# A change to a kernel

A Trainium2 kernel in Tile. Each change is traced through the code before it is run; then its result is given, and at the end why.

## The inputs

From the reference program:

~~~python
D_MODEL = 2048
BATCH = 1
SEQ = 256
DEPTH = 2
DEC_BATCH = 8
DEC_SEQ = 8
PAST_LEN = 2048
PAGE_SIZE = 128
EPS = 1e-6
GLA_WIDTH = D_MODEL // 2
GLA_HEADS = 4
GLA_DV = GLA_WIDTH // GLA_HEADS
GLA_DK = GLA_DV // 2
GLA_LOWRANK = 16
GK_NORM = 16.0
GLA_CHUNK = 64
POOL_WIDTH = D_MODEL - GLA_WIDTH
POOL_WINDOWS = (2, 4, 8, 16)
POOL_GROUPS = 4
POOL_GC = POOL_WIDTH // POOL_GROUPS
POOL_BUF = 15
D_FF = ((8 * D_MODEL // 3 + 255) // 256) * 256
Q_END = GLA_HEADS * GLA_DK
K_END = Q_END + GLA_HEADS * GLA_DK
V_END = K_END + GLA_WIDTH
G_END = V_END + GLA_WIDTH
GK_END = G_END + GLA_LOWRANK
IN_WIDTH = GK_END + POOL_WIDTH
kernel_name = "hymba_gla_pool_decoder_step"
_first_inputs = setup_inputs
_narrow_inputs = setup_inputs
~~~

The reference program's inputs, by name, type and shape:

~~~text
x_prompt: float32 [1, 256, 2048]
x_sample: float32 [8, 8, 2048]
state_gla: float32 [2, 8, 4, 128, 256]
state_pool: float32 [2, 8, 15, 1024]
norm_mix: float32 [2, 2048]
w_in: float32 [2, 2048, 4112]
w_gk_up: float32 [2, 16, 512]
b_gk: float32 [2, 512]
gla_norm: float32 [2, 256]
w_pool: float32 [2, 4, 256, 256]
pool_scale: float32 [2, 1024]
w_out: float32 [2, 2048, 2048]
norm_ffn: float32 [2, 2048]
w_gate: float32 [2, 2048, 5632]
w_up: float32 [2, 2048, 5632]
w_down: float32 [2, 5632, 2048]
norm_final: float32 [2048]
~~~

## The kernel

This version passes the check below. Parts that the changes do not touch are left out, as marked.

~~~python
import collections
from contextlib import ExitStack
import numpy as np
import concourse.bass as bass
import concourse.tile as tile
from concourse import mybir
F32 = mybir.dt.float32
F32R = mybir.dt.float32r
U8 = mybir.dt.uint8
AF = mybir.ActivationFunctionType
ALU = mybir.AluOpType
PSUM = bass.MemoryType.PSUM
P = 128
D_MODEL = 2048
NP = 256
NB, NS = 8, 8
T = NP + NB * NS
DEPTH = 2
EPS = 1e-6
H, DK, DV = 4, 128, 256
GW = 1024
LR = 16
GKN = 16.0
WINDOWS = (2, 4, 8, 16)
BUF = 15
D_FF = 5632
Q_END, K_END, V_END, G_END = 512, 1024, 2048, 3072
GK_END = G_END + LR
KT = D_MODEL // P
NFP = D_FF // 256
LEVELS = (1, 2, 4, 8, 16)
V_MIX, V_FFN, V_BGK, V_GN, V_PS = 0, 16, 32, 36, 38
V_LAYER = 46
V_FIN = DEPTH * V_LAYER
V_N = V_FIN + 16
IN_ORDER = (
# ... lines 37 to 39 left out
IN_BASE = {"k": Q_END, "q": 0, "u": GK_END, "v": K_END, "g": V_END}
FGROUPS = [(0, 1)] + [tuple(range(2 + 4 * i, 6 + 4 * i)) for i in range(5)]
RAW_BUFS, HL_BUFS = 4, 3
LOAD_AHEAD, SPLIT_AHEAD = 5, 2
WARM = 12
BESIDE = 260
class Unit:
    def __init__(self, src, nk, mm, evac=None, start=None):
        self.src, self.nk, self.mm, self.evac, self.start = src, nk, mm, evac, start
        self.raw = self.hl = None
        self.before_load = self.before_split = self.load = self.split = None
class Decoder:
    def __init__(self, tc, ctx, a):
        self.tc, self.nc, self.a = tc, tc.nc, a
        nc = self.nc
        pool = lambda name, bufs, **k: ctx.enter_context(tc.tile_pool(name=name, bufs=bufs, **k))
# ... lines 56 to 59 left out
        self.nrm = pool("nrm", 1)
# ... lines 61 to 63 left out
        self.vecs = const.tile([P, V_N], F32, name="vecs")
        nc.sync.dma_start(out=self.vecs, in_=a["vecs"])
        self.xT = self.act.tile([P, KT, T], F32, name="xT")
        self.xh = self.act.tile([P, KT, T], F32R, name="xh")
        self.xl = self.act.tile([P, KT, T], F32R, name="xl")
        self.ident = const.tile([P, P], F32, name="ident")
        self.ones = const.tile([P, P], F32, name="ones")
        self.masks = const.tile([P, 5 * 128 + 256], U8, name="masks")
        small = const.tile([P, 8], F32, name="small")
        self.sel4, self.warm, self.eps = small[:, 0:4], small[:, 4:5], small[:, 5:6]
        self.low, self.sign = small[:, 6:7], small[:, 7:8]
        self.wcnt = const.tile([P, 4, 16], F32, name="wcnt")
        self.sc = self.keep.tile([P, H, 384], F32, name="sc")
        self.scs = self.keep.tile([64, H, 64], F32, name="scs")
        self.q8 = self.keep.tile([P, H, 4, 2, 32], F32, name="q8")
# ... lines 79 to 82 left out
        self.gens = []
# ... lines 84 to 86 left out
    def smt(self, name):
        return self.sm.tile([P, 512], F32, tag="sm", name=name)
    def vec(self, l, base, i):
        c = base if l is None else l * V_LAYER + base
        return self.vecs[:, c + i : c + i + 1]
    def split(self, hi, lo, src, scale=None):
        nc = self.nc
        if scale is None:
            nc.scalar.copy(hi, src)
            nc.vector.tensor_tensor(lo, src, hi.bitcast(F32), ALU.subtract)
        else:
            nc.scalar.activation(hi, src, AF.Copy, scale=scale)
            nc.vector.scalar_tensor_tensor(lo, src, scale, hi.bitcast(F32), ALU.mult, ALU.subtract)
    def split2(self, his, los, srcs, scales=(None, None)):
        nc = self.nc
        for hi, x, s in zip(his, srcs, scales):
            if s is None:
                nc.scalar.copy(hi, x)
            else:
                nc.scalar.activation(hi, x, AF.Copy, scale=s)
        for hi, lo, x, s in zip(his, los, srcs, scales):
            if s is None:
                nc.vector.tensor_tensor(lo, x, hi.bitcast(F32), ALU.subtract)
            else:
                nc.vector.scalar_tensor_tensor(lo, x, s, hi.bitcast(F32), ALU.mult, ALU.subtract)
    def rsqrt(self, out, src, scale):
        nc = self.nc
        h, t, y = (self.nrm.tile([P, T], F32, tag="rs_" + n, name="rs_" + n) for n in "hty")
        nc.scalar.activation(t, src, AF.Ln, scale=scale, bias=self.eps)
        nc.scalar.activation(y, t, AF.Exp, scale=-0.5)
        nc.vector.tensor_scalar(h, src, -0.5 * scale, -0.5 * EPS, ALU.mult, ALU.add)
        nc.vector.tensor_tensor(t, y, y, ALU.mult)
        nc.vector.tensor_tensor(t, t, h, ALU.mult)
        nc.vector.scalar_tensor_tensor(out, t, 1.5, y, ALU.add, ALU.mult)
    def mm3(self, ps, hl, k, j, xh, xl, first, last):
        nc = self.nc
        wh = hl[:, 0, k * 256 + j * 128 : k * 256 + j * 128 + 128]
        wl = hl[:, 1, k * 256 + j * 128 : k * 256 + j * 128 + 128]
        nc.tensor.matmul(ps, wh, xh, start=first, stop=False)
        nc.tensor.matmul(ps, wh, xl, start=False, stop=False)
        nc.tensor.matmul(ps, wl, xh, start=False, stop=last)
    def pair_units(self, srcs, order, rhs, evac, nk=4):
        box = {}
        units = []
        for n, i in enumerate(order):
            def mm(hl, n=n, i=i):
                if n == 0:
                    box["ps"] = [self.acc.tile([P, 512], F32, tag="acc", name="acc") for _ in range(2)]
                for j in range(2):
                    for k in range(nk):
                        xh, xl = rhs(i * nk + k)
                        self.mm3(box["ps"][j][:, :T], hl, k, j, xh, xl,
                                 n == 0 and k == 0, n == len(order) - 1 and k == nk - 1)
                        self.beside()
            ev = (lambda: evac([t[:, :T] for t in box["ps"]])) if n == len(order) - 1 else None
            units.append(Unit(srcs[i], nk, mm, ev))
        return units
    def load(self, u):
        if u.before_load:
            u.before_load()
        u.raw = self.wp.tile([P, 1024], F32, tag="raw", name="raw", bufs=RAW_BUFS)
        if u.load:
            u.load(u)
        else:
            self.nc.sync.dma_start(out=u.raw[:, : u.nk * 256], in_=u.src)
    def split_unit(self, u):
        if u.before_split:
            u.before_split()
        n = u.nk * 256
        u.hl = self.wp.tile([P, 2, 1024], F32R, tag="hl", name="hl", bufs=HL_BUFS)
        if u.split:
            u.split(u)
        else:
            self.split(u.hl[:, 0, :n], u.hl[:, 1, :n], u.raw[:, :n])
    def run(self):
        us = self.units
        nl = ns = 0
        for i, u in enumerate(us):
            while nl < min(len(us), i + 1 + LOAD_AHEAD) and nl - ns < RAW_BUFS:
                self.load(us[nl])
                nl += 1
            while ns < min(len(us), i + 1 + SPLIT_AHEAD):
                if ns == nl:
                    self.load(us[nl])
                    nl += 1
                self.split_unit(us[ns])
                ns += 1
            if u.start:
# ... lines 175 to 179 left out
            if u.evac:
                self.later.append(u.evac)
            self.step()
        self.finish(self.later)
    def add_small(self, ns, f):
        self.small.append((ns, f))
    def beside(self):
        if not self.small:
            self.credit = 0
            return
        self.credit = min(self.credit, 0) + BESIDE
        while self.small and self.credit > 0:
            ns, f = self.small.popleft()
            self.credit -= ns
            f()
    def placed(self):
        while self.small:
            yield
    def step(self):
        for g in list(self.gens):
            try:
                next(g)
            except StopIteration:
                self.gens.remove(g)
    def add_square(self, m, x):
        nc = self.nc
        if m == 0:
            self.sq_acc = self.nrm.tile([P, T], F32, tag="sqa", name="sqa")
            nc.scalar.activation(self.sq_acc, x, AF.Square)
        else:
            s = self.nrm.tile([P, T], F32, tag="sq", name="sq", bufs=2)
            nc.scalar.activation(s, x, AF.Square)
            nc.gpsimd.tensor_tensor(self.sq_acc, self.sq_acc, s, ALU.add)
    def make_r(self):
        yield
        ps = self.smt("ps_r")
        self.nc.tensor.matmul(ps[:, :T], self.ones, self.sq_acc, start=True, stop=True)
        self.r = self.nrm.tile([P, T], F32, tag="r", name="r", bufs=2)
        yield
        self.rsqrt(self.r, ps[:, :T], 1.0 / D_MODEL)
    def new_x(self, ms, l, base):
        xs = [self.xT[:, m, :] for m in ms]
        self.split2([self.xh[:, m, :] for m in ms], [self.xl[:, m, :] for m in ms], xs,
                    [self.vec(l, base, m) for m in ms])
        for m, x in zip(ms, xs):
            self.add_square(m, x)
        if ms[1] == KT - 1:
            self.gens.append(self.make_r())
    def add_x(self, ms, ps):
        for m, p in zip(ms, ps):
            self.nc.vector.tensor_tensor(self.xT[:, m, :], self.xT[:, m, :], p, ALU.add)
    def mixer_units(self, l):
        nc, a = self.nc, self.a
        st = self.st = {"l": l, "q": 0, "P": False, "dh": {}, "o": {}, "turned": 0, "head": 0, "gate": 0}
        def rhs(k):
            return self.xh[:, k, :], self.xl[:, k, :]
        units = []
        for n, (kind, i) in enumerate(IN_ORDER):
            ev = getattr(self, "ev_" + kind)
            us = self.pair_units([a["w_in"][l, n, kq] for kq in range(4)], range(4), rhs,
                                 lambda ps, ev=ev, i=i: ev(ps, i))
            if (kind, i) == ("v", 0):
                us[3:3] = self.pool_units(l, 0)
                us[2:2] = self.pool_units(l, 1)
            if (kind, i) == ("v", 1):
                us[0].start = self.open_late
            if kind == "u" and i < 2:
                us[2:2] = self.pool_units(l, i + 2)
            units += us
        units[:8] = [u for ab in zip(units[:4], units[4:8]) for u in ab]
        units[0].start = self.open_early
        units[7].start = lambda: self.gens.append(self.gk_gen(l))
        order = [[2, 3, 0, 1]] * 8
        outs = [
            self.pair_units([a["w_out"][l, m, kq] for kq in range(4)], order[m], self.mix_rhs,
                            lambda ps, m=m: self.ev_out(ps, m))
            for m in range(8)
        ]
        units += outs[0][:2] + outs[1][:2] + outs[0][2:] + outs[1][2:]
        for us in outs[2:]:
            units += us
        outs[2][0].start = self.close_late
        return units
    def mix_rhs(self, k):
        st = self.st
        if k < 8:
            return st["oh"][:, k, :], st["ol"][:, k, :]
        return st["ph"][:, k - 8, :], st["pl"][:, k - 8, :]
    def open_early(self):
        st = self.st
        self.es = ExitStack()
        self.early = self.es.enter_context(self.tc.tile_pool(name="early", bufs=1))
        st["qk"] = self.ffb.tile([P, 8, T], F32, tag="ah", name="qk")
        st["PX"] = self.ffb.tile([P, 8, T], F32, tag="al", name="PX")
        st["kdt"] = self.keep.tile([P, 2, 512], F32, tag="kdt", name="kdt")
        st["kqt"] = self.keep.tile([P, 2, 512], F32R, tag="kqt", name="kqt")
        st["e8"] = self.keep.tile([P, H, 8], F32, tag="e8", name="e8")
    def open_late(self):
        self.es.close()
        self.es = ExitStack()
        self.late = self.es.enter_context(self.tc.tile_pool(name="late", bufs=1))
        st = self.st
        st["oh"] = self.ffb.tile([P, 8, T], F32R, tag="ah", name="oh")
        st["ol"] = self.ffb.tile([P, 8, T], F32R, tag="al", name="ol")
    def close_late(self):
        self.es.close()
    def ev_k(self, ps, i):
        for j in range(2):
            self.nc.vector.tensor_tensor(self.st["qk"][:, 4 + 2 * i + j, :], ps[j], self.r, ALU.mult)
    def ev_q(self, ps, i):
        for j in range(2):
            self.nc.vector.scalar_tensor_tensor(
                self.st["qk"][:, 2 * i + j, :], ps[j], DK ** -0.5, self.r, ALU.mult, ALU.mult)
        if i == 1:
            self.gens.append(self.level_gen())
    def gk_gen(self, l):
        nc, st = self.nc, self.st
        buf = self.early.tile([P, H * T], F32, tag="K", name="gkbuf", bufs=2)
        raw = buf[:, 0:256].rearrange("p (k c) -> p k c", c=LR)
        nc.sync.dma_start(out=raw, in_=self.a["w_gk"][l])
        wgu, lr, part = buf[:, 256:768], buf[:, 768 : 768 + T], buf[:, 0:T]
        for g in range(4):
            nc.sync.dma_start(out=wgu[32 * g : 32 * g + 32, :], in_=self.a["w_gk_up"][l])
        w = self.early.tile([P, 640], F32, tag="Q", name="gkw", bufs=2)[:, :512].rearrange(
            "p (k c) -> p k c", c=32)
        g16 = self.vecs[:, l * V_LAYER + V_MIX : l * V_LAYER + V_MIX + KT][:, :, None].to_broadcast([P, KT, LR])
        for i in range(2):
            nc.vector.tensor_tensor(w[:, :, LR * i : LR * i + LR], raw, g16, ALU.mult)
        u = self.early.tile([P, H * T], F32R, tag="K", name="gku", bufs=2)
        uh, ul = u[:, 0:512], u[:, 512:1024]
        yield
        ps = self.smt("ps_gk")[:, :T]
        for k in range(KT):
            c = 32 * (k % 4)
            nc.tensor.matmul(ps[c : c + 32, :], w[:, k, :], self.xT[:, k, :], start=(k < 4), stop=(k >= KT - 4))
        self.split(uh, ul, wgu)
        yield
        m = self.early.tile([P, 640], F32R, tag="Q", name="gkm", bufs=2)[:, :T]
        nc.vector.tensor_tensor(lr, ps, self.r, ALU.mult)
        nc.scalar.copy(m, lr)
        nc.vector.tensor_scalar(part, lr, self.low, None, ALU.mult)
        nc.vector.scalar_tensor_tensor(m, m.bitcast(F32), self.sign, part, ALU.mult, ALU.add)
        yield
        P4, X4 = st["PX"][:, 0:4, :], st["PX"][:, 4:8, :]
        zs = []
        for h in range(H):
            z = self.smt("ps_z")
            nc.tensor.matmul(z[:, :T], uh[:, h * 128 : (h + 1) * 128], m, start=True, stop=False)
            nc.tensor.matmul(z[:, :T], ul[:, h * 128 : (h + 1) * 128], m, start=False, stop=True)
            zs.append(z)
        yield
        for h in range(H):
            b = self.vec(l, V_BGK, h)
            nc.scalar.activation(X4[:, h, :], zs[h][:, :T], AF.Abs, bias=b)
            nc.vector.tensor_scalar(P4[:, h, :], zs[h][:, :T], b, 0.0, ALU.add, ALU.min)
        nc.scalar.activation(X4, X4, AF.Exp, scale=-1.0)
        nc.scalar.activation(X4, X4, AF.Ln, bias=1.0)
        nc.vector.tensor_tensor(P4, P4, X4, ALU.subtract)
        nc.gpsimd.memset(X4, 0.0)
        st["P"] = True
    def level_gen(self):
        nc, st = self.nc, self.st
        early = self.early
        while not st["P"]:
            yield
        q4, k4 = st["qk"][:, 0:4, :], st["qk"][:, 4:8, :]
        P4, X4 = st["PX"][:, 0:4, :], st["PX"][:, 4:8, :]
        Dp = early.tile([P, 2, H, 32], F32, tag="Dp", name="Dp")
        Ds = early.tile([64, H, 32], F32, tag="Ds", name="Ds")
        nc.gpsimd.memset(Dp, 0.0)
        nc.gpsimd.memset(Ds, 0.0)
        def halves(t, s, n):
            return t[:, :, 0:n].rearrange("p h (g two s) -> p h g two s", two=2, s=s)
        def blocks(K, Q, w, nb):
            pp, pq = self.smt("ps_lp"), self.smt("ps_ls")
            for h in range(H):
                for b in range(nb):
                    o = pp[32 * (b % 4) : 32 * (b % 4) + 32, (b // 4 * H + h) * w : (b // 4 * H + h + 1) * w] \
                        if b < 8 else pq[32 * (b - 8) : 32 * (b - 8) + 32, h * w : (h + 1) * w]
                    nc.tensor.matmul(o, K[:, h, 32 * b : 32 * b + 32], Q[:, h, w * b : w * b + w],
                                     start=True, stop=True)
            return pp, pq
        pp, pq = blocks(k4, q4, 32, 10)
        yield
        dm = self.masks[:, 640:896]
        flat = lambda t: t.rearrange("p t h c -> p (t h c)") if len(t.shape) == 4 else t.rearrange("p h c -> p (h c)")
        nc.vector.copy_predicated(flat(Dp), dm, pp[:, :256])
        nc.vector.copy_predicated(flat(Ds), dm[:64, :128], pq[:64, :128])
        pend = None
        for li, s in enumerate((1, 2, 4, 8, 16, 32, 64, 128)):
            n = T if s <= 4 else NP
            nh = n // 2
            Pv, Xv = halves(P4, s, n), halves(X4, s, n)
            qv, kv = halves(q4, s, n), halves(k4, s, n)
            Q = early.tile([P, 640], F32, tag="Q", name="Q", bufs=2)[:, : H * nh].rearrange("p (h c) -> p h c", h=H)
            Qv = Q.rearrange("p h (g s) -> p h g s", s=s)
            nc.scalar.activation(Qv, Pv[:, :, :, 1, :], AF.Exp, scale=1.0 / GKN)
            if s == 1:
                K = k4
            elif s < 32:
                K = early.tile([P, H * T], F32, tag="K", name="K", bufs=2)[:, : H * n].rearrange(
                    "p (h c) -> p h c", h=H)
                nc.scalar.activation(K, X4[:, :, 0:n], AF.Exp, scale=1.0 / GKN)
            else:
                K = early.tile([P, H * T], F32, tag="K", name="K", bufs=2)[:, : H * nh].rearrange(
                    "p (h c) -> p h c", h=H)
                nc.scalar.activation(K.rearrange("p h (g s) -> p h g s", s=s), Xv[:, :, :, 0, :],
                                     AF.Exp, scale=1.0 / GKN)
            nc.vector.tensor_tensor(Qv, Qv, qv[:, :, :, 1, :], ALU.mult)
            if s > 1 and s < 32:
                nc.vector.tensor_tensor(K, K, k4[:, :, 0:n], ALU.mult)
            elif s >= 32:
                Kv = K.rearrange("p h (g s) -> p h g s", s=s)
                nc.vector.tensor_tensor(Kv, Kv, kv[:, :, :, 0, :], ALU.mult)
            yield
            shape = [P, H, n // (2 * s), s]
            nc.vector.tensor_tensor(Xv[:, :, :, 0, :], Xv[:, :, :, 0, :],
                                    Pv[:, :, :, 1, s - 1 : s].to_broadcast(shape), ALU.add)
            nc.vector.tensor_tensor(Pv[:, :, :, 1, :], Pv[:, :, :, 1, :],
                                    Pv[:, :, :, 0, s - 1 : s].to_broadcast(shape), ALU.add)
            if s == 4:
                e8 = early.tile([P, 640], F32, tag="Q", name="e8q", bufs=2)[:, :256].rearrange("p (h c) -> p h c", h=H)
                nc.scalar.activation(e8, P4[:, :, NP:T], AF.Exp, scale=1.0 / GKN)
                nc.scalar.copy(st["e8"], e8[:, :, 7::8])
                for qd in range(2):
                    c = slice(32 * qd, 32 * qd + 32)
                    part = lambda t: t[:, :, c].rearrange("p h (j t) -> p h j t", j=4)
                    nc.vector.tensor_tensor(self.q8[:, :, :, qd, 8 * qd : 8 * qd + 8], part(e8),
                                            part(q4[:, :, NP:T]), ALU.mult)
                self.gens.append(self.kd_sample())
            yield
            if pend:
                pend()
            if s <= 16:
                pp, pq = blocks(K, Q, 16, n // 32)
                def pend(s=s, li=li, pp=pp, pq=pq):
                    sel = lambda t: flat(t).rearrange("p (g two s) -> p g two s", two=2, s=s)[:, :, 1, :]
                    mk = self.masks[:, 128 * li : 128 * li + 128]
                    v = lambda t: t.rearrange("p (g s) -> p g s", s=s)
                    nc.vector.copy_predicated(sel(Dp), v(mk), v(pp[:, :128]))
                    if s <= 4:
                        nc.vector.copy_predicated(sel(Ds), v(mk[:64, :64]), v(pq[:64, :64]))
            elif s == 32:
                ps = self.smt("ps_32")
                for h in range(H):
                    for b in range(4):
                        o = 64 * (b % 2)
                        c = (b // 2 * H + h) * 32
                        nc.tensor.matmul(ps[o : o + 32, c : c + 32], K[:, h, 32 * b : 32 * b + 32],
                                         Q[:, h, 32 * b : 32 * b + 32], start=True, stop=True)
                def pend(ps=ps):
                    for o in (0, 64):
                        self.put(o, 32, o + 32, ps[o : o + 32, :256].rearrange("p (t h c) -> p t h c", t=2, h=H))
            elif s == 64:
                ps = self.smt("ps_64")
                for h in range(H):
                    for b in range(2):
                        c = (b * H + h) * 64
                        nc.tensor.matmul(ps[0:64, c : c + 64], K[:, h, 64 * b : 64 * b + 64],
                                         Q[:, h, 64 * b : 64 * b + 64], start=True, stop=True)
                def pend(ps=ps):
                    self.put(0, 64, 64, ps[0:64, :].rearrange("p (t h c) -> p t h c", t=2, h=H))
            else:
                ps = self.smt("ps_128")
                for h in range(H):
                    nc.tensor.matmul(ps[:, 128 * h : 128 * h + 128], K[:, h, :], Q[:, h, :], start=True, stop=True)
                def pend(ps=ps):
                    nc.scalar.copy(self.sc[:, :, 128:256], ps.rearrange("p (h c) -> p h c", h=H))
        kd = early.tile([P, H * T], F32, tag="K", name="kd", bufs=2)[:, : H * NP].rearrange(
            "p (h c) -> p h c", h=H)
        nc.scalar.activation(kd, X4[:, :, 0:NP], AF.Exp, scale=1.0 / GKN)
        nc.vector.tensor_tensor(kd, kd, k4[:, :, 0:NP], ALU.mult)
        yield
        pend()
        yield
        yield
        for b4 in range(4):
            self.put(32 * b4, 32, 32 * b4, Dp[32 * b4 : 32 * b4 + 32], nc.gpsimd.tensor_copy)
        for b in range(2):
            nc.gpsimd.tensor_copy(self.scs[32 * b : 32 * b + 32, :, 32 * b : 32 * b + 32], Ds[32 * b : 32 * b + 32])
        pss = []
        for t in range(2):
            ps = self.smt("ps_kd")
            for h in range(H):
                nc.tensor.transpose(ps[:, 128 * h : 128 * h + 128], kd[:, h, 128 * t : 128 * t + 128], self.ident)
            pss.append(ps)
        yield
        for t in range(2):
            nc.scalar.copy(st["kdt"][:, t, :], pss[t])
        st["levels"] = True
    def put(self, p0, w, c0, src, copy=None):
        full = self.sc[p0 : p0 + w]
        for t in range(2):
            (copy or self.nc.scalar.copy)(full[:, :, 256 * t + c0 : 256 * t + c0 + w], src[:, t])
    def kd_sample(self):
        nc, st = self.nc, self.st
        early = self.early
        k4, X4 = st["qk"][:, 4:8, NP:T], st["PX"][:, 4:8, NP:T]
        kd = early.tile([P, 640], F32, tag="Q", name="kds", bufs=2)[:, :256].rearrange("p (h c) -> p h c", h=H)
        kq = early.tile([P, H * T], F32, tag="K", name="kq", bufs=2)[:, :1024].rearrange(
            "p (h b a t) -> p h b a t", h=H, b=8, a=4)
        nc.scalar.activation(kd, X4, AF.Exp, scale=1.0 / GKN)
        nc.vector.tensor_tensor(kd, kd, k4, ALU.mult)
        self.stack(kd.rearrange("p h (b t) -> p h b t", t=8), kq, (0, 2), (1, 3))
        for _ in range(3):
            yield
        pss = []
        for qd in range(2):
            ps = self.smt("ps_kq")
            for h in range(H):
                nc.tensor.transpose(ps[:, 128 * h : 128 * h + 128],
                                    kq[:, h, 4 * qd : 4 * qd + 4].rearrange("p b a t -> p (b a t)"), self.ident)
            pss.append(ps)
        yield
        for qd in range(2):
            nc.scalar.copy(st["kqt"][:, qd, :], pss[qd])
    def stack(self, x, out, his, los):
        nc = self.nc
        hi = self.nrm.tile([P, 4, 8, 8], F32R, tag="sthi", name="sthi")
        n = x.shape[1]
        hv = hi[:, :n]
        nc.scalar.copy(hv, x)
        for i in his:
            nc.gpsimd.tensor_copy(out[:, :, :, i, :], hv.bitcast(F32))
        for i in los:
            nc.vector.tensor_tensor(out[:, :, :, i, :], x, hv.bitcast(F32), ALU.subtract)
    def ev_u(self, ps, i):
        nc, st = self.nc, self.st
        early, l = self.early, st["l"]
        n = BUF + NP
        EP = early.tile([P, 2, n], F32, tag="EP", name="EP")
        ES = early.tile([P, 2, NB, BUF + NS], F32, tag="ES", name="ES")
        stg = early.tile([P, 2, NB, BUF], F32, tag="stg", name="stg")
        nc.sync.dma_start(out=stg, in_=self.a["bufT"][l, :, 2 * i : 2 * i + 2])
        nc.gpsimd.memset(EP[:, :, 0:BUF], 0.0)
        for j in range(2):
            nc.vector.tensor_tensor(EP[:, j, BUF:], ps[j][:, :NP], self.r[:, :NP], ALU.mult)
            nc.vector.tensor_tensor(ES[:, j, :, BUF:], ps[j][:, NP:].rearrange("p (b t) -> p b t", t=NS),
                                    self.r[:, NP:].rearrange("p (b t) -> p b t", t=NS), ALU.mult)
        nc.scalar.copy(ES[:, :, :, 0:BUF], stg)
        self.gens.append(self.pool_gen(l, i, EP, ES))
    def pool_gen(self, l, i, EP, ES):
        nc, st = self.nc, self.st
        early = self.early
        w = WINDOWS[i]
        np_, ns_ = BUF + NP, BUF + NS
        cp, cs, off = EP, ES.rearrange("p c b t -> p (c b) t"), 0
        s = 1
        bufs = []
        while s < w:
            lo = BUF - (w - 2 * s)
            ap = early.tile([P, 2, np_], F32, tag="AP", name="AP", bufs=2)
            as_ = early.tile([P, 2 * NB, ns_], F32, tag="AS", name="AS", bufs=2)
            nc.vector.tensor_tensor(ap[:, :, lo:], cp[:, :, lo:], cp[:, :, lo - s : np_ - s], ALU.add)
            nc.vector.tensor_tensor(as_[:, :, lo:], cs[:, :, lo:], cs[:, :, lo - s : ns_ - s], ALU.add)
            cp, cs = ap, as_
            s *= 2
            if s < w and s < 8:
                yield
        nc.vector.tensor_tensor(cp[:, :, BUF : BUF + 16], cp[:, :, BUF : BUF + 16],
                                self.wcnt[:, i : i + 1, :].to_broadcast([P, 2, 16]), ALU.mult)
        so = early.tile([P, 2, NB + 1, BUF], F32, tag="so", name="so")
        nc.scalar.copy(so[:, :, 0:NB, :], ES[:, :, :, NS:])
        nc.scalar.copy(so[:, :, NB, :], EP[:, :, NP:])
        yield
        nc.sync.dma_start(out=self.a["pool_out"][l, i], in_=so)
        if w <= 4:
            yield
        d = early.tile([P, 640], F32, tag="Q", name="d", bufs=2).rearrange("p (c t) -> p c t", c=2)
        nc.vector.scalar_tensor_tensor(d[:, :, 0:NP], cp[:, :, BUF:], 1.0 / w, EP[:, :, BUF:], ALU.mult, ALU.subtract)
        for j in range(2):
            nc.vector.scalar_tensor_tensor(
                d[:, j, NP:].rearrange("p (b t) -> p b t", t=NS), cs[:, NB * j : NB * j + NB, BUF:], 1.0 / w,
                ES[:, j, :, BUF:], ALU.mult, ALU.subtract)
        dh = early.tile([P, 2, T], F32R, tag="dh", name="dh")
        dl = early.tile([P, 2, T], F32R, tag="dl", name="dl")
        self.split(dh, dl, d)
        st["dh"][i] = (dh, dl)
    def pool_units(self, l, i):
        st = self.st
        def rhs(k):
            dh, dl = st["dh"][i]
            return dh[:, k, :], dl[:, k, :]
        def evac(ps):
            if i == 3:
                st["ph"] = self.ffb.tile([P, 8, T], F32R, tag="ah", name="ph")
                st["pl"] = self.ffb.tile([P, 8, T], F32R, tag="al", name="pl")
            ms = (2 * i, 2 * i + 1)
            self.split2([st["ph"][:, m, :] for m in ms], [st["pl"][:, m, :] for m in ms], ps,
                        [self.vec(l, V_PS, m) for m in ms])
        return self.pair_units([self.a["w_pool"][l, i]], [0], rhs, evac, nk=2)
    def ev_v(self, ps, h):
        late = self.late
        vT = late.tile([P, 2, T], F32, tag="vT", name="vT", bufs=2)
        for j in range(2):
            self.nc.vector.tensor_tensor(vT[:, j, :], ps[j], self.r, ALU.mult)
        self.gens.append(self.head_gen(h, vT))
    def load_state(self, l, h, qd):
        s = self.late.tile([P, 4, DV], F32, tag="S", name="S", bufs=2)
        self.nc.sync.dma_start(out=s, in_=self.a["s0"][l, h, :, 4 * qd : 4 * qd + 4])
        self.st.setdefault("S", {}).setdefault(h, []).append(s)
    def head_gen(self, h, vT):
        nc, st, late = self.nc, self.st, self.late
        l = st["l"]
        a = self.a
        while st["turned"] != h:
            yield
        vq = late.tile([P, 2, 8, 4, 8], F32, tag="vq", name="vq")
        self.stack(vT[:, :, NP:].rearrange("p c (b t) -> p c b t", t=8), vq, (0, 1), (2, 3))
        yield
        while st["head"] != h:
            yield
        if h == 0:
            self.load_state(l, 0, 0)
        self.load_state(l, h, 1)
        S = st["S"].pop(h)
        p1, p2, p3 = self.smt("ps_vt"), self.smt("ps_vs"), self.smt("ps_vq")
        turn = lambda o, x: self.add_small(110, lambda: nc.tensor.transpose(o, x, self.ident))
        for c in range(2):
            for t in range(2):
                o = 256 * t + 128 * c
                turn(p1[:, o : o + 128], vT[:, c, 128 * t : 128 * t + 128])
        for c in range(2):
            turn(p2[:64, 128 * c : 128 * c + 128], vT[:, c, NP:])
        for c in range(2):
            for t in range(2):
# ... lines 606 to 609 left out
        st["turned"] += 1
        while not st.get("levels"):
            yield
        vt = late.tile([P, 2, DV], F32, tag="vt", name="vt")
        vs = late.tile([64, DV], F32, tag="vs", name="vs")
        vqt = late.tile([P, 4, 2, DV], F32R, tag="vqt", name="vqt")
        nc.scalar.copy(vs, p2[:64, :DV])
        nc.scalar.copy(vt.rearrange("p t v -> p (t v)"), p1)
        for b4 in range(4):
            nc.scalar.activation(vqt[:, b4].rearrange("p t v -> p (t v)"), p3, AF.Copy,
                                 scale=self.sel4[:, b4 : b4 + 1])
        while h >= 2 and st["gate"] <= h - 2:
            yield
        yield
        def state_mm(qd):
            pss = []
            for half in range(2):
                pz = self.smt("ps_sn")
                self.add_small(230, lambda pz=pz, half=half: nc.tensor.matmul(
                    pz, st["kqt"][:, qd, 128 * h : 128 * h + 128],
                    vqt[:, 2 * half : 2 * half + 2, qd, :], start=True, stop=True))
                pss.append(pz)
            return pss
        def state_out(qd, pss):
            for b4 in range(4):
                b = 4 * qd + b4
                nc.vector.scalar_tensor_tensor(
                    S[qd][:, b4, :], S[qd][:, b4, :], st["e8"][:, h, b : b + 1],
                    pss[b4 // 2][:, 256 * (b4 % 2) : 256 * (b4 % 2) + 256], ALU.mult, ALU.add)
            nc.sync.dma_start(out=a["s_sample"][l, h, :, 4 * qd : 4 * qd + 4], in_=S[qd])
        rows = self.ident.rearrange("p (j q t) -> p q j t", j=4, q=4)[:, 0:2]
        os_ = self.smt("ps_os")[:, :DV]
        def seq4(qd):
            for j in range(4):
                nc.tensor.matmul(os_[32 * j : 32 * j + 32, :], self.q8[:, h, j, qd, :], S[qd][:, j, :],
                                 start=(qd == 0), stop=(qd == 1))
        def out_mm(c):
            po = self.smt("ps_o")
            vc = slice(128 * c, 128 * c + 128)
            self.add_small(450, lambda: nc.tensor.matmul(
                po[:, :NP], vt[:, 0, vc], self.sc[:, h, 0:256], start=True, stop=False))
            self.add_small(220, lambda: nc.tensor.matmul(
                po[:, 128:NP], vt[:, 1, vc], self.sc[:, h, 256:384], start=False, stop=True))
            return po
        def out_mm2(c, po):
            vc = slice(128 * c, 128 * c + 128)
            self.add_small(220, lambda: nc.tensor.matmul(
                po[:, NP:T], vs[:, vc], self.scs[:, h, :], start=True, stop=False))
            self.add_small(220, lambda: nc.tensor.matmul(po[:, NP:T], qs[:, vc], rows, start=False, stop=True))
        def out(c, po):
            nc.scalar.activation(o[:, c, :], po[:, :T], AF.Copy, scale=self.vec(l, V_GN, c))
            nc.scalar.activation(sq[c], po[:, :T], AF.Square)
        pos = [out_mm(0), out_mm(1)]
        for qd in range(2):
            self.add_small(430, lambda qd=qd: seq4(qd))
        yield
        yield from self.placed()
        qs = late.tile([P, DV], F32, tag="qs", name="qs")
        nc.scalar.copy(qs, os_)
        pss = state_mm(0)
        for c in range(2):
# ... lines 671 to 673 left out
        o = late.tile([P, 2, T], F32, tag="o", name="o", bufs=2)
        sq = [self.nrm.tile([P, T], F32, tag="sq", name="osq", bufs=2) for _ in range(2)]
        for c in range(2):
            out(c, pos[c])
        nc.gpsimd.tensor_tensor(sq[0], sq[0], sq[1], ALU.add)
        state_out(0, pss)
        pss = state_mm(1)
# ... lines 681 to 693 left out
        sp = late.tile([P, DV], F32, tag="qs", name="sp")
        nc.scalar.copy(sp, pS[:, :DV])
        nc.sync.dma_start(out=a["s_prompt"][l, h], in_=sp)
        ro = self.nrm.tile([P, T], F32, tag="sqa", name="ro")
# ... lines 698 to 702 left out
    def ev_g(self, ps, h):
        nc, late = self.nc, self.late
        ts = []
        for j in range(2):
            t = late.tile([P, T], F32, tag="gt", name="gt", bufs=2)
            nc.vector.tensor_tensor(t, ps[j], self.r, ALU.mult)
            ts.append(t)
        for t in ts:
            nc.scalar.activation(t, t, AF.Silu)
        self.gens.append(self.gate_gen(ts, h))
    def gate_gen(self, ts, h):
        st = self.st
        while h not in st["o"]:
            yield
        for j, t in enumerate(ts):
            self.nc.gpsimd.tensor_tensor(t, t, st["o"][h][:, j, :], ALU.mult)
        st["gate"] += 1
        yield
        m = 2 * h
        self.split2([st["oh"][:, m + j, :] for j in range(2)], [st["ol"][:, m + j, :] for j in range(2)], ts)
    def ev_out(self, ps, m2):
        l = self.st["l"]
        ms = (2 * m2, 2 * m2 + 1)
        self.add_x(ms, ps)
        self.new_x(ms, l, V_FFN)
    def ffn_units(self, l):
        a = self.a
        units = []
        def rhs(k):
            return self.xh[:, k, :], self.xl[:, k, :]
        groups = [dict(pairs=g, n=2 * len(g), tiles=None) for g in FGROUPS]
        def gate_up(gi, pi):
# ... lines 735 to 737 left out
            def ev_gate(ps):
                box["s"] = []
                for j in range(2):
                    t = self.ffp.tile([P, T], F32, tag="ft", name="ft", bufs=4)
                    self.nc.vector.tensor_tensor(t, ps[j], self.r, ALU.mult)
                    box["s"].append(t)
                for t in box["s"]:
                    self.nc.scalar.activation(t, t, AF.Silu)
                    self.nc.gpsimd.tensor_tensor(t, t, self.r, ALU.mult)
            def ev_up(ps):
                if g["tiles"] is None:
                    g["tiles"] = (self.ffb.tile([P, 8, T], F32R, tag="ah", name="ah"),
                                  self.ffb.tile([P, 8, T], F32R, tag="al", name="al"))
                ah, al = g["tiles"]
                for j in range(2):
                    t = box["s"][j]
                    self.nc.vector.tensor_tensor(t, t, ps[j], ALU.mult)
                self.split2([ah[:, 2 * pi + j, :] for j in range(2)], [al[:, 2 * pi + j, :] for j in range(2)],
                            box["s"])
# ... lines 757 to 764 left out
            def arhs(k):
                return g["tiles"][0][:, k, :], g["tiles"][1][:, k, :]
            def evac(ps, m2):
                ms = (2 * m2, 2 * m2 + 1)
                if last:
                    self.out_x(ms, ps, l)
                else:
                    self.add_x(ms, ps)
# ... lines 773 to 788 left out
    def open_ffn(self):
        self.es = ExitStack()
        self.ffp = self.es.enter_context(self.tc.tile_pool(name="ffp", bufs=1))
    def close_ffn(self):
        self.es.close()
    def out_x(self, ms, ps, l):
# ... lines 795 to 798 left out
        for m, p in zip(ms, ps):
# ... lines 800 to 803 left out
            else:
                s = self.nrm.tile([P, T], F32, tag="sq", name="sq", bufs=2)
# ... lines 806 to 812 left out
        us = self.units
        u0 = us[0]
        u0.load, u0.split = self.first_load, self.first_split
# ... lines 816 to 818 left out
        us[8].before_load = self.load_constants
# ... lines 820 to 826 left out
    def load_x(self, m, n):
        self.nc.sync.dma_start(out=self.xT[:, m : m + n, :], in_=self.a["xT"][:, m : m + n, :])
    def split_x(self, m0, n):
        for m in range(m0, m0 + n):
            self.split(self.xh[:, m, :], self.xl[:, m, :], self.xT[:, m, :], self.vec(0, V_MIX, m))
    def first_load(self, u):
        self.load_x(0, 2)
        self.nc.sync.dma_start(out=u.raw[:, :512], in_=u.src[:, :512])
        self.load_x(2, 2)
        self.nc.sync.dma_start(out=u.raw[:, 512:], in_=u.src[:, 512:])
    def first_split(self, u):
        for i in range(2):
            c = slice(512 * i, 512 * i + 512)
            self.split(u.hl[:, 0, c], u.hl[:, 1, c], u.raw[:, c])
            self.split_x(2 * i, 2)
    def load_constants(self):
        nc, a = self.nc, self.a
        nc.sync.dma_start(out=self.ident, in_=a["ident"])
        nc.sync.dma_start(out=self.wcnt, in_=a["wcnt"])
        nc.sync.dma_start(out=self.sel4, in_=a["sel4"])
        mf = self.early.tile([P, H * T], F32, tag="K", name="mf", bufs=2)[:, :896]
        nc.sync.dma_start(out=mf, in_=a["masks"])
        self.mf = mf
    def first_squares(self):
        nc = self.nc
        q = [self.ffb.tile([P, 8, T], F32, tag=t, name="q" + t) for t in ("ah", "al")]
        add = lambda a, b: nc.vector.tensor_tensor(a, a, b, ALU.add)
# ... lines 854 to 865 left out
        self.sq_acc = self.nrm.tile([P, T], F32, tag="sqa", name="sqa")
# ... lines 867 to 874 left out
    def _layer(self, l):
        units = self.mixer_units(l)
        st = self.st
        u0 = units[0].start
        def begin():
            self.st = st
            if u0:
                u0()
        units[0].start = begin
        return units + self.ffn_units(l)
    def finish(self, evacs):
# ... lines 886 to 894 left out
        rs = self.nrm.tile([P, T], F32, tag="r", name="fin_r", bufs=2)
# ... lines 896 to 903 left out
def decoder_kernel(tc, a):
    with ExitStack() as ctx:
        d = Decoder(tc, ctx, a)
        with tc.manual_schedule():
            d.build()
def _pairs(w, cols):
    L, K, _ = w.shape
    b = np.stack([w[:, :, c : c + 256] for c in cols], axis=1)
    return np.ascontiguousarray(
        b.reshape(L, len(cols), K // 512, 4, P, 256).transpose(0, 1, 2, 4, 3, 5)).reshape(
            L, len(cols), K // 512, P, 1024)
def _cols(v):
    return v.reshape(-1, P).T
def _constants():
    masks = np.zeros((P, 5 * 128 + 256), np.float32)
# ... lines 919 to 929 left out
_OUTS = {
# ... lines 931 to 935 left out
def kernel(**inputs):
# ... lines 937 to 967 left out
    for name, arr in arrays.items():
        ins[f"in_{name}"] = arr
        args[name] = nc.dram_tensor(f"in_{name}", arr.shape, mybir.dt.from_np(arr.dtype), kind="ExternalInput").ap()
    for name, shape in _OUTS.items():
        args[name] = nc.dram_tensor(f"out_{name}", shape, F32, kind="ExternalOutput").ap()
# ... lines 973 to 983 left out
~~~

## The check

Each version is built for the chip and then run in the instruction-level simulator with its race detector on. The run must end, and the outputs must be finite and agree with the reference within bounds. A version can fail by a data race, a semaphore race, a deadlock, NaN or inf, wrong values, a read of memory that it has not written, or a refusal by the build. The simulator fills memory that was never written with NaN and refuses most reads of bytes that still belong to an earlier tile. Tile gives a tile its slot at its first write; tiles of one tag take their slots in the order in which the code first writes them, while other ready work may be reordered; a deadlock over slots is found when the kernel is built.

## Change 1, to the kernel above

~~~diff
--- before.py
+++ after.py
@@ -240,7 +240,7 @@
                                  lambda ps, ev=ev, i=i: ev(ps, i))
             if (kind, i) == ("v", 0):
                 us[3:3] = self.pool_units(l, 0)
-                us[2:2] = self.pool_units(l, 1)
+                us[1:1] = self.pool_units(l, 1)
             if (kind, i) == ("v", 1):
                 us[0].start = self.open_late
             if kind == "u" and i < 2:
@@ -290,8 +290,7 @@
         for j in range(2):
             self.nc.vector.scalar_tensor_tensor(
                 self.st["qk"][:, 2 * i + j, :], ps[j], DK ** -0.5, self.r, ALU.mult, ALU.mult)
-        if i == 1:
-            self.gens.append(self.level_gen())
+        self.st["q"] += 1
     def gk_gen(self, l):
         nc, st = self.nc, self.st
         buf = self.early.tile([P, H * T], F32, tag="K", name="gkbuf", bufs=2)
@@ -337,6 +336,7 @@
         nc.vector.tensor_tensor(P4, P4, X4, ALU.subtract)
         nc.gpsimd.memset(X4, 0.0)
         st["P"] = True
+        self.gens.append(self.level_gen())
     def level_gen(self):
         nc, st = self.nc, self.st
         early = self.early
@@ -359,59 +359,57 @@
                     nc.tensor.matmul(o, K[:, h, 32 * b : 32 * b + 32], Q[:, h, w * b : w * b + w],
                                      start=True, stop=True)
             return pp, pq
-        pp, pq = blocks(k4, q4, 32, 10)
-        yield
-        dm = self.masks[:, 640:896]
-        flat = lambda t: t.rearrange("p t h c -> p (t h c)") if len(t.shape) == 4 else t.rearrange("p h c -> p (h c)")
-        nc.vector.copy_predicated(flat(Dp), dm, pp[:, :256])
-        nc.vector.copy_predicated(flat(Ds), dm[:64, :128], pq[:64, :128])
-        pend = None
-        for li, s in enumerate((1, 2, 4, 8, 16, 32, 64, 128)):
+        def factors(s):
             n = T if s <= 4 else NP
             nh = n // 2
             Pv, Xv = halves(P4, s, n), halves(X4, s, n)
-            qv, kv = halves(q4, s, n), halves(k4, s, n)
             Q = early.tile([P, 640], F32, tag="Q", name="Q", bufs=2)[:, : H * nh].rearrange("p (h c) -> p h c", h=H)
-            Qv = Q.rearrange("p h (g s) -> p h g s", s=s)
-            nc.scalar.activation(Qv, Pv[:, :, :, 1, :], AF.Exp, scale=1.0 / GKN)
-            if s == 1:
-                K = k4
-            elif s < 32:
-                K = early.tile([P, H * T], F32, tag="K", name="K", bufs=2)[:, : H * n].rearrange(
+            nc.scalar.activation(Q.rearrange("p h (g s) -> p h g s", s=s), Pv[:, :, :, 1, :], AF.Exp, scale=1.0 / GKN)
+            K = Kv = None
+            if s > 1:
+                w = n if s < 32 else nh
+                K = early.tile([P, H * T], F32, tag="K", name="K", bufs=2)[:, : H * w].rearrange(
                     "p (h c) -> p h c", h=H)
-                nc.scalar.activation(K, X4[:, :, 0:n], AF.Exp, scale=1.0 / GKN)
-            else:
-                K = early.tile([P, H * T], F32, tag="K", name="K", bufs=2)[:, : H * nh].rearrange(
-                    "p (h c) -> p h c", h=H)
-                nc.scalar.activation(K.rearrange("p h (g s) -> p h g s", s=s), Xv[:, :, :, 0, :],
-                                     AF.Exp, scale=1.0 / GKN)
-            nc.vector.tensor_tensor(Qv, Qv, qv[:, :, :, 1, :], ALU.mult)
-            if s > 1 and s < 32:
-                nc.vector.tensor_tensor(K, K, k4[:, :, 0:n], ALU.mult)
-            elif s >= 32:
-                Kv = K.rearrange("p h (g s) -> p h g s", s=s)
-                nc.vector.tensor_tensor(Kv, Kv, kv[:, :, :, 0, :], ALU.mult)
-            yield
+                Kv = halves(K, s, n)[:, :, :, 0, :] if s < 32 else K.rearrange("p h (g s) -> p h g s", s=s)
+                if s < 32:
+                    nc.scalar.activation(K, X4[:, :, 0:n], AF.Exp, scale=1.0 / GKN)
+                else:
+                    nc.scalar.activation(Kv, Xv[:, :, :, 0, :], AF.Exp, scale=1.0 / GKN)
             shape = [P, H, n // (2 * s), s]
             nc.vector.tensor_tensor(Xv[:, :, :, 0, :], Xv[:, :, :, 0, :],
                                     Pv[:, :, :, 1, s - 1 : s].to_broadcast(shape), ALU.add)
-            nc.vector.tensor_tensor(Pv[:, :, :, 1, :], Pv[:, :, :, 1, :],
-                                    Pv[:, :, :, 0, s - 1 : s].to_broadcast(shape), ALU.add)
-            if s == 4:
-                e8 = early.tile([P, 640], F32, tag="Q", name="e8q", bufs=2)[:, :256].rearrange("p (h c) -> p h c", h=H)
-                nc.scalar.activation(e8, P4[:, :, NP:T], AF.Exp, scale=1.0 / GKN)
-                nc.scalar.copy(st["e8"], e8[:, :, 7::8])
-                for qd in range(2):
-                    c = slice(32 * qd, 32 * qd + 32)
-                    part = lambda t: t[:, :, c].rearrange("p h (j t) -> p h j t", j=4)
-                    nc.vector.tensor_tensor(self.q8[:, :, :, qd, 8 * qd : 8 * qd + 8], part(e8),
-                                            part(q4[:, :, NP:T]), ALU.mult)
-                self.gens.append(self.kd_sample())
-            yield
-            if pend:
-                pend()
+            if s < 128:
+                nc.vector.tensor_tensor(Pv[:, :, :, 1, :], Pv[:, :, :, 1, :],
+                                        Pv[:, :, :, 0, s - 1 : s].to_broadcast(shape), ALU.add)
+            return Q, K, Kv
+        def scaled(s, Q, K, Kv):
+            n = T if s <= 4 else NP
+            Qv = Q.rearrange("p h (g s) -> p h g s", s=s)
+            nc.vector.tensor_tensor(Qv, Qv, halves(q4, s, n)[:, :, :, 1, :], ALU.mult)
+            if s > 1:
+                nc.vector.tensor_tensor(Kv, Kv, halves(k4, s, n)[:, :, :, 0, :], ALU.mult)
+        levels = (1, 2, 4, 8, 16, 32, 64, 128)
+        ready = {1: factors(1)}
+        yield
+        ready[2] = factors(2)
+        while st["q"] < 2:
+            yield
+        pp, pq = blocks(k4, q4, 32, 10)
+        dm = self.masks[:, 640:896]
+        flat = lambda t: t.rearrange("p t h c -> p (t h c)") if len(t.shape) == 4 else t.rearrange("p h c -> p (h c)")
+        def diagonal(pp=pp, pq=pq):
+            nc.vector.copy_predicated(flat(Dp), dm, pp[:, :256])
+            nc.vector.copy_predicated(flat(Ds), dm[:64, :128], pq[:64, :128])
+        pend = diagonal
+        for li, s in enumerate(levels):
+            Q, K, Kv = ready.pop(s)
+            scaled(s, Q, K, Kv)
+            if s == 1:
+                K = k4
+            yield
+            pend()
             if s <= 16:
-                pp, pq = blocks(K, Q, 16, n // 32)
+                pp, pq = blocks(K, Q, 16, (T if s <= 4 else NP) // 32)
                 def pend(s=s, li=li, pp=pp, pq=pq):
                     sel = lambda t: flat(t).rearrange("p (g two s) -> p g two s", two=2, s=s)[:, :, 1, :]
                     mk = self.masks[:, 128 * li : 128 * li + 128]
@@ -419,6 +417,8 @@
                     nc.vector.copy_predicated(sel(Dp), v(mk), v(pp[:, :128]))
                     if s <= 4:
                         nc.vector.copy_predicated(sel(Ds), v(mk[:64, :64]), v(pq[:64, :64]))
+                if s == 8:
+                    ready[16] = factors(16)
             elif s == 32:
                 ps = self.smt("ps_32")
                 for h in range(H):
@@ -445,6 +445,23 @@
                     nc.tensor.matmul(ps[:, 128 * h : 128 * h + 128], K[:, h, :], Q[:, h, :], start=True, stop=True)
                 def pend(ps=ps):
                     nc.scalar.copy(self.sc[:, :, 128:256], ps.rearrange("p (h c) -> p h c", h=H))
+            yield
+            if s == 1:
+                ready[4] = factors(4)
+                e8 = self.nrm.tile([P, 4, 8, 8], F32, tag="sthi", name="e8q").rearrange("p h b t -> p h (b t)")
+                nc.scalar.activation(e8, P4[:, :, NP:T], AF.Exp, scale=1.0 / GKN)
+                nc.scalar.copy(st["e8"], e8[:, :, 7::8])
+                for qd in range(2):
+                    c = slice(32 * qd, 32 * qd + 32)
+                    part = lambda t: t[:, :, c].rearrange("p h (j t) -> p h j t", j=4)
+                    nc.vector.tensor_tensor(self.q8[:, :, :, qd, 8 * qd : 8 * qd + 8], part(e8),
+                                            part(q4[:, :, NP:T]), ALU.mult)
+            elif s == 2:
+                self.gens.insert(0, self.kd_sample())
+            elif s == 4:
+                ready[8] = factors(8)
+            elif s <= 32:
+                ready[4 * s] = factors(4 * s)
         kd = early.tile([P, H * T], F32, tag="K", name="kd", bufs=2)[:, : H * NP].rearrange(
             "p (h c) -> p h c", h=H)
         nc.scalar.activation(kd, X4[:, :, 0:NP], AF.Exp, scale=1.0 / GKN)
@@ -543,17 +560,15 @@
         nc.scalar.copy(so[:, :, NB, :], EP[:, :, NP:])
         yield
         nc.sync.dma_start(out=self.a["pool_out"][l, i], in_=so)
-        if w <= 4:
-            yield
-        d = early.tile([P, 640], F32, tag="Q", name="d", bufs=2).rearrange("p (c t) -> p c t", c=2)
-        nc.vector.scalar_tensor_tensor(d[:, :, 0:NP], cp[:, :, BUF:], 1.0 / w, EP[:, :, BUF:], ALU.mult, ALU.subtract)
-        for j in range(2):
-            nc.vector.scalar_tensor_tensor(
-                d[:, j, NP:].rearrange("p (b t) -> p b t", t=NS), cs[:, NB * j : NB * j + NB, BUF:], 1.0 / w,
-                ES[:, j, :, BUF:], ALU.mult, ALU.subtract)
+        if w == 4:
+            yield
+        es, cw = ES.rearrange("p c b t -> p (c b) t")[:, :, BUF:], cs[:, :, BUF:]
+        nc.vector.scalar_tensor_tensor(EP[:, :, BUF:], cp[:, :, BUF:], 1.0 / w, EP[:, :, BUF:], ALU.mult, ALU.subtract)
+        nc.vector.scalar_tensor_tensor(es, cw, 1.0 / w, es, ALU.mult, ALU.subtract)
         dh = early.tile([P, 2, T], F32R, tag="dh", name="dh")
         dl = early.tile([P, 2, T], F32R, tag="dl", name="dl")
-        self.split(dh, dl, d)
+        rows = lambda t: t[:, :, NP:].rearrange("p c (b t) -> p c b t", t=NS)
+        self.split2([dh[:, :, :NP], rows(dh)], [dl[:, :, :NP], rows(dl)], [EP[:, :, BUF:], ES[:, :, :, BUF:]])
         st["dh"][i] = (dh, dl)
     def pool_units(self, l, i):
         st = self.st
~~~

### Trace

1. The diff, hunk by hunk.
- `us[1:1] = self.pool_units(l, 1)`: pool 1's unit moves one place earlier inside the `v 0` pair (tags `acc`, `dh`, `dl`).
- `ev_q` counts `st["q"]`; `gk_gen` now appends `level_gen`.
- `level_gen`: `factors(s)` makes the exponentials ahead and updates P4 and X4; `scaled` multiplies by q and k afterwards, and K only in its even halves (tags `Q`, `K`).
- The diagonal copies become the first `pend`; `factors(16)` follows the matmuls of level 8.
- e8 moves to `nrm` tag `sthi`; `kd_sample` enters at the front of `gens`.
- `pool_gen`: `d` disappears, EP and ES are overwritten in place, one yield is dropped for w = 2.

2. Is pool 1's `dh` ready at its earlier place, and is the single `dh` slot used in order? `IN_ORDER` and part of `run` are left out. The insert tests imply that `u 1` carries pool 3, `u 0` pool 2, and `v 0` pools 1 and 0. Take an evac as issued in the following unit's iteration. Pool 1 (w = 4) is created during u0's first unit and yields after the first sum, after `so`, and after the DMA; the fourth `next` writes `dh`. That is u0's fourth iteration (after pool 2 in that pair), so before `v 0` starts. For w = 2 the loop has no yield, so the first `next` ends after `so` and the second writes `dh`. The new order is v0_0, pool1, v0_1, v0_2, pool0, v0_3. The first `next` falls in v0_0, the second in pool1's `self.step()`, which follows its matmuls. So pool 0's `dh` write stands after pool 1's reads and before pool 0's reads. Closed; the dropped yield matches the move.

3. Do the accumulators permit it? v0_0 takes two `acc` tiles; u0's evac is issued in that iteration; pool1 then takes two. Pool 1's evac is issued in v0_1, before pool0. At most v0's pair and one other pair overlap, as before the move. The `acc` count itself is left out; the interleaved first pairs already need four, which suffices.

4. Does the in-place EP write destroy anything needed? `so` copies `EP[:, :, NP:]` and `ES[:, :, :, NS:]` before the yield, and the DMA reads `so`. `cp` and `cs` are `ap` and `as_` for every w >= 2. The output and in1 of the `scalar_tensor_tensor` have the same pattern, element for element, and the Trainium skill limits the split-half two-port modes to single-source ops. ES viewed as `(c b) t` has 16 rows, like `as_`. `dh[:, :, :NP]` and `rows(dh)` cover columns 0-255 and 256-319, all of T. Shapes match: [P,2,256] with [P,2,256], and [P,2,8,8] with [P,2,8,8]. Closed.

5. Does the start gate still imply that q and k exist? `st["q"]` starts at 0 in `mixer_units`; both `ev_q` calls raise it; `while st["q"] < 2: yield` precedes the first q4 or k4 read. The old code started after q's evac 1, so k was complete by then. `factors(1)` and `factors(2)` read only P4 and X4, written and zeroed before `st["P"] = True`. Closed.

6. Is the recurrence the same? In `factors`, Q and K are exponentiated first, X is updated from old P next, and P last. That is the old order for each s, and factors are called 1, 2, 4, 8, 16, 32, 64, 128. P's update at s = 128 is dropped; no later printed read of P4 exists, and kd uses X4. e8 is taken after `factors(4)`, the state it had before. For positions NP:T nothing changes after s = 4, since n = NP then, so `kd_sample` later reads the right X4.

7. Do the unscaled odd halves of K matter? `blocks` multiplies all 32 key columns, so odd-half rows now hold exp(X) without k. They are written and finite. Level s stands for key in the even half and query in the odd half; odd-half rows held a meaningless product before too, so the mask must already exclude them. `_constants` is left out, but the Dp result needed that exclusion already.

8. `Q` and `K` have two slots each. Let step 1 be the `next` that does `blocks(k4, q4, 32, 10)` and `scaled(1)`.
- Before it: F1.Q, F2.Q and F2.K are held; gkw, gkm, gkbuf and gku have had their last reads by gk_gen's z matmuls.
- Step 2: diagonal copies, matmuls of level 1, F1.Q ends. Step 3: `factors(4)` takes Q and K; `scaled(2)`. Step 4: matmuls of level 2 end F2.
- Step 5: `kd_sample` inserted, `scaled(4)`. Step 6: kds takes F2.Q's slot and kq F2.K's; matmuls of level 4 end F4.
- Step 7: `factors(8)` takes F4's slot of tag `K`, and a slot of tag `Q`. Step 8: matmuls of level 8, then `factors(16)`.

9. At step 8, is K deadlocked? kq lives until the transposes, three yields after step 6, so step 9. F8.K has its last read in `blocks(K, Q, 16, ...)` directly above `ready[16] = factors(16)`, so F8.K's slot is the one that becomes free without kq. Were the older slot demanded, ACT would wait for step 9's transposes on TensorE; the next unit's weights are already split by `SPLIT_AHEAD`, and the transposes need only kq. No cycle is shown either way.

10. Remaining trips. Step 9: transposes come first in `gens`, then `factors(32)` (4*s with s = 8) takes kq's slot. Step 11: `factors(64)` after F16 ended in step 10. Step 13: `factors(128)` after F32 ended in step 12. Every `ready.pop(s)` has its entry. Step 17: kd takes a free K slot, one step sooner than the old 18, so `open_late` is not reached sooner relative to it.

11. PSUM: each level's `pend()` precedes the next pair of `sm` tiles, so two are live, plus two ps_kq for one step, copied in step 10 before the level's next matmuls. The pool's count is left out, but four live zs in `gk_gen` need four.

12. `sthi`: e8q is finished within step 3; `stack` writes the next `sthi` in step 6. Both are 256 fp32 columns. e8q is fully written before its reads. q8's WAR against the previous layer is a tracked dependency. The new operands are SBUF views with at most three free dimensions.

13. No fault was found. The riskiest access is `factors(16)`'s K write while kq is live, closed by its place after the level 8 matmuls. What is left are the unseen mask lines and the slot policy. The forecast is a pass.

Verdict before the run: it passes the check (chance of passing: 86 in 100).

### Result

The version passed the check. It also gave the right result on a Trainium2 chip.

## Why change 1 passed

A near version deadlocked:

~~~text
DeadlockException: Deadlock detected!
Tile EP_1291 (needed by I-1295, InstMemset from kernel.py::523) is waiting for a slot of tag 'EP' (without tag= or offset=, a tile's tag is its name) of pool 'early' (bufs=1); all of that tag's slots are held by EP_1028.
Tile K_1194 (needed by I-1195, InstActivation from kernel.py::374) is waiting for a slot of tag 'K' (without tag= or offset=, a tile's tag is its name) of pool 'early' (bufs=2); all of that tag's slots are held by K_1066, kq_1154.
If the tiles on a line above must be live at the same time, raise bufs= for their tag or give some of them another tag.
  line 982, in kernel: with tile.TileContext(nc) as tc:
~~~

From that version to this one (the hunks that bear on the fault; 2 others are left out):

~~~diff
--- before.py
+++ after.py
@@ -415,4 +418,6 @@
                     if s <= 4:
                         nc.vector.copy_predicated(sel(Ds), v(mk[:64, :64]), v(pq[:64, :64]))
+                if s == 8:
+                    ready[16] = factors(16)
             elif s == 32:
                 ps = self.smt("ps_32")
@@ -442,17 +447,20 @@
                     nc.scalar.copy(self.sc[:, :, 128:256], ps.rearrange("p (h c) -> p h c", h=H))
             yield
-            if 4 * s <= 128:
+            if s == 1:
+                ready[4] = factors(4)
+                e8 = self.nrm.tile([P, 4, 8, 8], F32, tag="sthi", name="e8q").rearrange("p h b t -> p h (b t)")
+                nc.scalar.activation(e8, P4[:, :, NP:T], AF.Exp, scale=1.0 / GKN)
+                nc.scalar.copy(st["e8"], e8[:, :, 7::8])
+                for qd in range(2):
+                    c = slice(32 * qd, 32 * qd + 32)
+                    part = lambda t: t[:, :, c].rearrange("p h (j t) -> p h j t", j=4)
+                    nc.vector.tensor_tensor(self.q8[:, :, :, qd, 8 * qd : 8 * qd + 8], part(e8),
+                                            part(q4[:, :, NP:T]), ALU.mult)
+            elif s == 2:
+                self.gens.insert(0, self.kd_sample())
+            elif s == 4:
+                ready[8] = factors(8)
+            elif s <= 32:
                 ready[4 * s] = factors(4 * s)
-                if 4 * s == 4:
-                    e8 = self.nrm.tile([P, 4, 8, 8], F32, tag="sthi", name="e8q").rearrange("p h b t -> p h (b t)")
-                    nc.scalar.activation(e8, P4[:, :, NP:T], AF.Exp, scale=1.0 / GKN)
-                    nc.scalar.copy(st["e8"], e8[:, :, 7::8])
-                    for qd in range(2):
-                        c = slice(32 * qd, 32 * qd + 32)
-                        part = lambda t: t[:, :, c].rearrange("p h (j t) -> p h j t", j=4)
-                        nc.vector.tensor_tensor(self.q8[:, :, :, qd, 8 * qd : 8 * qd + 8], part(e8),
-                                                part(q4[:, :, NP:T]), ALU.mult)
-            if s == 2:
-                self.gens.append(self.kd_sample())
         kd = early.tile([P, H * T], F32, tag="K", name="kd", bufs=2)[:, : H * NP].rearrange(
             "p (h c) -> p h c", h=H)
~~~

The place that could most easily have broken is `factors(16)`, because tag `K` has two slots and `kq` holds one of them until its transposes. At that point `kq` and level 8's K hold both slots. The passing code writes `if s == 8:` `ready[16] = factors(16)` directly after `blocks(K, Q, 16, ...)`, so level 8's K has had its last read issued and its slot can be freed without `kq`.

The near version called `factors(4 * s)` at s = 4, before `scaled(8)`. Its message shows `K_1194` waiting while `K_1066` and `kq_1154` hold tag `K`. `K_1066` is likely level 8's K, and `K_1194` level 16's.

Releasing level 8's K needs `blocks` at level 8, which needs `scaled(8)`. On VectorE that stands behind the X update of `factors(16)`, and that update waits for the blocked exponential's read of X. Releasing `kq` needs transposes issued after those matmuls on TensorE. Both ways out lead back to the blocked write. The waiting `EP_1291` is likely a consequence.

The deciding rule is a tag's slot count against the order of last reads and first writes; it comes from the code and the message.

The trace in hindsight. The forecast was right. Step 8 decided it: `kq` at step 6, `factors(8)` at 7, `factors(16)` after level 8's matmuls at 8; step 9 named the slot freed. A recount gives the same positions, including the transposes at step 9 and `kd` at 17. Step 9's remark on the older slot being demanded was not run. Steps 2 and 3 rested on a guess at `IN_ORDER`, `run` and the `acc` count, step 7 on the unseen masks, and step 11 on the unseen `sm` count. The pass shows that none of these broke this build, though it does not confirm each guess; the chip run also gave the right result. Step 7's finite odd halves rest on `nc.scalar.activation(K, X4[:, :, 0:n], ...)`, which writes all of K.

To carry over. When factors are computed ahead into a two-slot tag that a side generator also uses, list the holders at each first write and check that one holder's last read can finish without any instruction queued behind that write.
